# A change to a kernel

A Trainium2 kernel in raw Bass. Each change is traced through the code before it is run; then its result is given, and at the end why.

## The inputs

From the reference program:

~~~python
D_MODEL = 1024
BATCH = 1
SEQ = 256
DEPTH = 4
CHUNK = 64
N_MIXERS = 3
EPS = 1e-6
D_FF = 4 * D_MODEL
MEM_LEN = 256
X_HEADS = 4
X_HEAD_DIM = 256
X_WIDTH = X_HEADS * X_HEAD_DIM
SSM_D_INNER = 2 * D_MODEL
SSM_HEAD_DIM = 64
SSM_HEADS = SSM_D_INNER // SSM_HEAD_DIM
SSM_GROUPS = 8
SSM_HPG = SSM_HEADS // SSM_GROUPS
SSM_STATE = 128
SSM_CONV = 4
SSM_BC = SSM_GROUPS * SSM_STATE
SSM_CONV_DIM = SSM_D_INNER + 2 * SSM_BC
SSM_IN = SSM_D_INNER + SSM_CONV_DIM + SSM_HEADS + X_WIDTH
DIFF_HEADS = 8
DIFF_HEAD_DIM = 64
DIFF_V_DIM = 2 * DIFF_HEAD_DIM
DIFF_QK = DIFF_HEADS * 2 * DIFF_HEAD_DIM
DIFF_WIDTH = DIFF_HEADS * DIFF_V_DIM
DIFF_IN = 2 * DIFF_QK + DIFF_WIDTH + X_WIDTH
Q_BLOCK = 128
SGU_BLOCK = 128
SGU_GROUPS = 8
SGU_WIDTH = D_MODEL
SGU_GROUP_DIM = SGU_WIDTH // SGU_GROUPS
SGU_IN = 2 * SGU_WIDTH + X_WIDTH
N_SSM = (DEPTH + 2) // 3
N_DIFF = (DEPTH + 1) // 3
N_SGU = DEPTH // 3
kernel_name = 'hybrid_streaming_encoder_trunk'
~~~

The reference program's inputs, by name, type and shape:

~~~text
x: float32 [1, 256, 1024]
mem: float32 [1, 256, 1024]
norm_mix: float32 [4, 1024]
norm_ffn: float32 [4, 1024]
mem_norm: float32 [1024]
w_mem_kv: float32 [4, 1024, 2048]
xq_norm: float32 [4, 256]
xk_norm: float32 [4, 256]
w_ff1: float32 [4, 1024, 4096]
w_ff2: float32 [4, 4096, 1024]
w_in_ssm: float32 [2, 1024, 7200]
ssm_conv_w: float32 [2, 4, 4096]
ssm_conv_b: float32 [2, 4096]
ssm_dt_bias: float32 [2, 32]
ssm_a_log: float32 [2, 32]
ssm_d: float32 [2, 32]
ssm_gate_norm: float32 [2, 2048]
w_out_ssm: float32 [2, 3072, 1024]
w_in_diff: float32 [1, 1024, 4096]
diff_q_norm: float32 [1, 64]
diff_k_norm: float32 [1, 64]
diff_lq1: float32 [1, 64]
diff_lk1: float32 [1, 64]
diff_lq2: float32 [1, 64]
diff_lk2: float32 [1, 64]
diff_sub_norm: float32 [1, 128]
w_out_diff: float32 [1, 2048, 1024]
w_in_sgu: float32 [1, 1024, 3072]
sgu_v_norm: float32 [1, 1024]
sgu_w_s: float32 [1, 8, 128, 128]
sgu_b_s: float32 [1, 8, 128]
w_out_sgu: float32 [1, 2048, 1024]
~~~

## The kernel

This version passes the check below. Parts that the changes do not touch are left out, as marked.

~~~python
import math
from contextlib import ExitStack
import numpy as np
import concourse.bass as bass
from concourse import mybir
F32 = mybir.dt.float32
F32R = mybir.dt.float32r
I32 = mybir.dt.int32
ALU = mybir.AluOpType
ACT = mybir.ActivationFunctionType
AX = mybir.AxisListType
P = 128
D, SEQ, DEPTH, DFF = 1024, 256, 4, 4096
MEM = 256
TT = SEQ // P
XH, XD = 4, 256
DIN, SH, SG, SHD, SN, TAPS = 2048, 32, 8, 64, 128, 4
# ... lines 18 to 25 left out
UK = 2
UNIT = UK * COLS
RING = 4
AHEAD = 4
KIND = [i % 3 for i in range(DEPTH)]
SSM, DIFF, SGU = 0, 1, 2
# ... lines 32 to 35 left out
PC = {}
# ... lines 37 to 39 left out
    PC[_name] = _n
    _n += _w
NPC = _n
# ... lines 43 to 59 left out
        self.done = self.act = self.dve = 0
        self.before = []
# ... lines 62 to 71 left out
        self.done = plan.n_jobs
# ... lines 73 to 80 left out
class Plan:
    def __init__(self):
        self.steps, self.units, self.release = [], [], []
# ... lines 84 to 86 left out
        self.threads, self.parts, self.n = [], {}, {}
# ... lines 88 to 118 left out
        job = Job(self, (bank,), act, dve)
# ... lines 120 to 124 left out
    def spawn(self, thread, delay=0):
        entry = [delay, thread, len(self.units), None]
        self.threads.append(entry)
        if delay == 0:
            self.advance(entry)
# ... lines 130 to 154 left out
    def unit(self, form, src, weight, job, first, last, part, at=None, nf=0, then=None):
        u = len(self.units)
        self.units.append(weight)
        if last:
            job.finish(self)
            self.release.append(("job", job.done))
        else:
            self.n_used += 1
            self.release.append(("used", self.n_used))
        on = self.low_part_on(u)
        self.lo_on.append(on)
        self.n_lo[on] += 1
        self.lo_n.append(self.n_lo[on])
        self.work(1.06, 1.23 * on, 2.88 if form == "feat" else 2.72)
        self.step("mm", w=u, u=u, form=form, src=src, job=job, first=first, last=last, part=part, at=at, nf=nf)
# ... lines 170 to 172 left out
    def block(self, form, src, weight, col, job, then):
        for n in range(4):
            self.unit(form, src, (weight, n * UK, col), job, n == 0, n == 3, self.parts[src][n], ((2 * n, 2 * n + 1),) * 2,
# ... lines 176 to 180 left out
    def turn(self, src, m, dst, hi, lo, gain, ready):
        job = self.misc_job(True, True)
        self.step("turn", src=src, m=m, dst=dst, hi=hi, lo=lo, gain=gain, ready=ready, job=job)
        return job
    def sum_squares(self, src, nb, x_dve=0):
        self.step("ssq", src=src, nb=nb, n=self.count("ssq"), x_dve=x_dve, rms=self.n.get("rms", 0), rms_ffn=self.n.get("rms_ffn", 0))
    def rms(self, what):
        n = self.count("rms")
        self.step("rms", what=what, n=n, ssq=self.n["ssq"])
        return n
# ... lines 191 to 193 left out
    def row_norm(self, job, groups, r, dst, tile, gain):
        if self.turning:
            self.until(lambda: not self.turning)
        self.turning = True
        job.read_act(self)
        self.step("norm_sq", job=job, groups=groups, r=r)
        def rest():
# ... lines 201 to 204 left out
                self.step("norm_r", job=job, groups=groups, n=n, red=self.n["norm_red"])
            else:
                self.step("norm_r", job=job, groups=groups, n=n, red=0)
                yield 1
# ... lines 209 to 215 stand in the diff
            self.ready[dst, tile // 4] = tj.act
            self.turning = False
        self.spawn(rest())
    def normed(self, src, weight, col, groups, r, dst, n, gain):
        job = self.stream_job(True, True)
        self.block("nat", src, weight, col, job, lambda: self.row_norm(job, groups, r, dst, 4 * n, gain))
    def plain(self, form, src, weight, col, evac, **kw):
        job = self.stream_job(True, False)
        self.block(form, src, weight, col, job, lambda: self.evac(job, evac, **kw))
        return job
    def key(self, i, n):
        self.normed("mem", ("w_mem_kv", i), n * COLS, 2, ("m", self.r_m), "kT", n, ("xk", i))
    def value(self, i, n):
        self.v_act[n] = self.plain("nat", "mem", ("w_mem_kv", i), (2 + n) * COLS, "v", nb=n, r=("m", self.r_m))
    def query(self, i, weight, col, n, r):
        self.normed("hT", weight, col + n * COLS, 2, r, "qT", n, ("xq", i))
    def head(self, i, h):
        n = i * XH + h
        while ("kT", h // 2) not in self.ready or ("qT", h // 2) not in self.ready:
            yield 1
        qk = max(self.ready["kT", h // 2], self.ready["qT", h // 2])
        yield from self.in_order("x_turn", n - 1)
        job = self.misc_job(True, True, read=False)
# ... lines 239 to 243 left out
        yield 1, "x_norm"
        self.step("x_norm", n=n, job=job)
        yield 1, "x_turn"
        yield from self.in_order("x_turn", n)
        yield from self.in_order("x_out", n - 1)
        pT = self.misc_job(True, False)
        self.step("x_turn", n=n, job=pT)
        yield 1, "x_out"
        yield from self.in_order("x_out", n)
        while h // 2 not in self.v_act:
            yield 1
        job = self.misc_job(True, True)
        self.step("x_out", n=n, h=h, pT=pT.act, v=self.v_act[h // 2].act, job=job)
        self.parts["cross", h] = job
    def cross(self, i, spacing):
        for h in range(XH):
# ... lines 260 to 283 stand in the diff
            kind, l = KIND[i], count[KIND[i]]
            count[kind] += 1
            self.ready, self.v_act = {}, {}
            (self.ssm, self.diff, self.sgu)[kind](i, l)
# ... lines 288 to 298 stand in the diff
                yield 1
    def accumulators(self):
        a = Job(self, (2 * self.pair ^ 2, (2 * self.pair ^ 2) + 1), False, True)
        b = Job(self, (2 * self.pair, 2 * self.pair + 1), False, True)
        return a, b
    def into_x(self, a, b, last4, what, gain, scaled):
# ... lines 305 to 309 left out
        def first_turns():
            if what == "turn":
                self.parts["hT"] = []
                for m in range(2):
                    self.parts["hT"].append(self.turn("x", m, "hT", (2 * m, 2 * m + 1), (2 * m, 2 * m + 1), (gain[0], gain[1] + 2 * m),
                                                      ("dve_free", a.dve)))
        ua(a, 0, False, None)
# ... lines 317 to 322 stand in the diff
            yield 1
            for m in (2, 3):
                self.parts["hT"].append(self.turn("x", m, "hT", (2 * m, 2 * m + 1), (2 * m, 2 * m + 1), (gain[0], gain[1] + 2 * m),
                                                  ("dve_free", b.dve)))
            self.misc = (4, 5, 6, 7)
            self.sum_squares("x", 0, a.dve)
            yield 1
            self.sum_squares("x", 1, b.dve)
            if gain[0] == "norm_ffn":
                yield 1
# ... lines 333 to 348 stand in the diff
        name = (("w_out_ssm", "w_out_diff", "w_out_sgu")[kind], l)
        a, b = self.accumulators()
        def unit(n, job, nb, last, then):
            key, tile, at = order[n]
            self.until(lambda: key in self.parts)
            self.unit("nat", "act", (name, tile, nb * COLS), job, n == 0, last, self.parts[key], at, then=then)
        last = len(order) - 2
        for n in range(last):
            for nb, job in enumerate((a, b)):
                unit(n, job, nb, False, None)
        self.until(lambda: all(key in self.parts for key, _, _ in order) and not self.threads)
        self.misc = (4, 5)
        self.into_x(a, b, (lambda *s: unit(last, *s), lambda *s: unit(last + 1, *s)), "turn", ("norm_ffn", 8 * i), False)
        for key, _, _ in order:
            del self.parts[key]
    def ffn(self, i):
# ... lines 365 to 367 left out
        def relu2(job, b):
# ... lines 369 to 375 left out
            self.spawn(rest())
# ... lines 377 to 398 left out
        what, gain = "store", None
        if i + 1 < DEPTH:
            what, gain = ("scale", i + 1) if KIND[i + 1] == SSM else ("turn", ("norm_mix", 8 * (i + 1)))
        self.into_x(acc[0], acc[1], (lambda *s: unit(nblk - 1, 0, *s), lambda *s: unit(nblk - 1, 2, *s)), what, gain, True)
    def ssm(self, i, l):
# ... lines 404 to 413 left out
        job = self.misc_job(False, True, read=False)
        job.done = 0
# ... lines 416 to 445 left out
        ready = {}
# ... lines 447 to 487 left out
        for what, k in (("bc", 16), ("bc", 24), ("xs", 0), ("z", 0), ("xs", 1), ("bc", 20), ("z", 1), ("bc", 28), ("q", 0), ("xs", 2), ("z", 2),
                        ("xs", 3), ("q", 1), ("z", 3), ("v", 0), ("v", 1)):
# ... lines 490 to 503 left out
        mix = [(("mix", g), 2 * g, ((g, 8 + g),) * 2) for g in range(SG)]
# ... lines 505 to 516 left out
        job = self.misc_job(True, False)
        self.step("decay", n=l + 1, job=job)
        self.decay_act = job.act
    def diff(self, i, l):
# ... lines 521 to 565 left out
        for half in range(2):
# ... lines 567 to 578 left out
        mix = [(("mix", m), 2 * m, ((2 * m, 2 * m + 1), (8 + 2 * m, 9 + 2 * m))) for m in range(4)]
# ... lines 580 to 582 left out
    def sgu(self, i, l):
# ... lines 584 to 628 left out
        mix = [(("mix", m), 2 * m, ((2 * m, 2 * m + 1),) * 2) for m in range(4)]
        cross = [(("cross", h), 8 + 2 * h, ((CROSS0 + 2 * h, CROSS0 + 2 * h + 1),) * 2) for h in range(XH)]
        self.out_projection(i, l, SGU, mix + cross)
def bass_trunk(nc, A, out):
    plan = Plan()
    steps, NU = plan.steps, len(plan.units)
    ctx = ExitStack()
    with ctx:
# ... lines 637 to 652 left out
        memT = (sb("memT_hi", [P, 8, MEM], F32R), sb("memT_lo", [P, 8, MEM], F32R))
        kT = sb("kT", [P, 8, MEM])
        v = sb("v", [P, TT, D])
        raw = sb("raw", [P, RING, UNIT])
        w_hi_t = sb("w_hi_t", [P, RING, UNIT], F32R)
        w_lo_t = sb("w_lo_t", [P, RING, UNIT], F32R)
        mix = sb("mix", [P, TT, DIN])
        qT = sb("qT", [P, 8, SEQ])
        consts = sb("consts_sb", [P, NCN])
        pc = sb("percol_sb", [P, NPC])
# ... lines 663 to 681 left out
        dv = sb("dv", [P, TT, D], F32, o_act + 24 * SEQ * 4)
# ... lines 683 to 686 left out
        E = sb("E", [P, TT, HPG * P], F32, o_s2 + 4096)
# ... lines 688 to 691 left out
        sgain = sb("sgain", [P, D], F32, o_s2)
# ... lines 693 to 698 left out
        r_m, r_x, r_ff = stat(2), stat(2), stat(2)
# ... lines 700 to 711 left out
        ps = ctx.enter_context(nc.psum_tensor("ps", [P, 8, 512], F32))
        def sem(name):
            return ctx.enter_context(nc.semaphore(name))
        raw_in = [sem(f"raw_in{s}") for s in range(RING)]
# ... lines 716 to 722 stand in the diff
        red_new, rn_new, pool_chain = sem("red_new"), sem("rn_new"), sem("pool_chain")
        conv_in, conv_out = sem("conv_in"), sem("conv_out")
        dt_abs, dt_exp, adt_new = sem("dt_abs"), sem("dt_exp"), sem("adt_new")
        mv_new, m_new, xdt_new, xw_new, yg_new, yg_sq = [sem(n) for n in ("mv_new", "m_new", "xdt_new", "xw_new", "yg_new", "yg_sq")]
        gr_new, mix_new, x_pn = sem("gr_new"), sem("mix_new"), sem("x_pn")
# ... lines 728 to 734 stand in the diff
        dist = consts[:, CN["dist"]:CN["dist"] + 384]
        sgu_mask = consts[:, CN["sgu_mask"]:CN["sgu_mask"] + P]
        def col(name, k=0):
            return pc[:, PC[name] + k:PC[name] + k + 1]
        def src_view(name):
            return {"mem": mix[:, :, D:2 * D], "xn": mix[:, :, 0:D], "x": x[:, :, :], "mix": mix[:, :, :]}[name]
        T = {"memT": memT, "hT": hT, "act": actT}
        R = {"m": r_m, "x": r_x}
        def gains(step):
            g = step["gain"]
# ... lines 745 to 749 left out
        def turn_gains(step):
            name, i = step["gain"]
# ... lines 752 to 757 left out
            return [col("xk", 2 * i), col("xk", 2 * i + 1)]
        block = ctx.enter_context(nc.Block())
        @block.sync
        def _(sp):
# ... lines 762 to 785 stand in the diff
            low = [0]
            def link(ins):
                links[0] += 1
# ... lines 789 to 807 left out
            def lo_to(n):
                while low[0] < min(n, NU):
                    u = low[0]
                    if plan.lo_on[u] == 0:
                        pool.wait_ge(w_hi, u + 1)
                        for h in range(2):
                            c = slice(h * COLS, (h + 1) * COLS)
                            ins = pool.tensor_tensor(w_lo_t[:, u % RING, c], raw[:, u % RING, c], w_hi_t[:, u % RING, c].bitcast(F32), ALU.subtract)
                        ins.then_inc(w_lo[0], 1)
                    low[0] += 1
            for s in steps:
                k = s["kind"]
                lo_to(s["w"] + AHEAD if k == "mm" else s["w"] + AHEAD - 1)
                if k == "rms":
                    pool.wait_ge(sumsq, s["ssq"])
                    parts = (ss_mem if s["what"] == "mem" else ss_x).rearrange("p (t n) -> p t n", t=TT)
                    link(pool.tensor_tensor(ss, parts[:, :, 0], parts[:, :, 1], ALU.add))
                    rsqrt({"mem": r_m, "x": r_x}[s["what"]], ss, D).then_inc(r_new, 1)
# ... lines 826 to 832 left out
                elif k == "ssd_prep":
                    g = s["g"]
                    if g == 0:
                        pool.wait_ge(consts_in, 16)
                        pool.wait_ge(rows_in, 16)
                        pool.wait_ge(adt_new, s["l"] + 1)
                    else:
                        pool.wait_ge(job_done, s["done"])
# ... lines 841 to 853 left out
                elif k == "group_r":
                    pool.wait_ge({"yg_sq": yg_sq, "act_free": act_free, "sg_red": sg_red}[s["squares"][0]], s["squares"][1])
                    a, n = s["first"], s["count"]
                    rsqrt(r_y[:, a:a + n], ssy[:, a:a + n], {SSM: GW, DIFF: 2 * DHD, SGU: SGW}[s["what"]]).then_inc(gr_new, 1)
            lo_to(NU)
        @block.tensor
        def _(pe):
            def banks_free(job):
                for b in job.before:
                    if b.act:
                        pe.wait_ge(act_free, b.act)
                    if b.dve:
                        pe.wait_ge(dve_free, b.dve)
            def split(job):
                pe.wait_ge(act_free, job.act)
                pe.wait_ge(dve_free, job.dve)
            pe.wait_ge(ident_in, 16)
            for s in steps:
                k = s["kind"]
                if k == "mm":
                    job, u, first, last = s["job"], s["u"], s["first"], s["last"]
                    hi, lo = T[{"mem": "memT", "hT": "hT", "act": "act"}[s["src"]]]
# ... lines 876 to 883 left out
                    pe.wait_ge(w_lo[plan.lo_on[u]], plan.lo_n[u])
                    wh, wl = w_hi_t[:, u % RING, :], w_lo_t[:, u % RING, :]
                    if s["form"] == "nat":
                        for t in range(TT):
                            o = ps[:, job.banks[t], :]
                            tok = slice(t * P, (t + 1) * P)
                            for c in range(UK):
                                ah, al = hi[:, s["at"][0][c], tok], lo[:, s["at"][1][c], tok]
                                n = slice(c * COLS, (c + 1) * COLS)
# ... lines 893 to 898 stand in the diff
                            for f in range(4):
                                o = ps[:, job.banks[f // 2], (f % 2) * SEQ:(f % 2 + 1) * SEQ]
                                n = slice(c * COLS + f * P, c * COLS + (f + 1) * P)
                                pe.matmul(o, wh[:, n], ah, start=first and c == 0 and f % 2 == 0, stop=False, skip_group_check=True)
                                pe.matmul(o, wh[:, n], al, start=False, stop=False, skip_group_check=True)
                                mm = pe.matmul(o, wl[:, n], ah, start=False, stop=last and c == UK - 1, skip_group_check=True)
                    else:
                        o = ps[:, job.banks[0], 0:SEQ]
                        for kt in range(8):
                            n = slice(kt * P, (kt + 1) * P)
                            pe.matmul(o, wh[:, n], hi[:, kt, :], start=kt == 0, stop=False)
                            pe.matmul(o, wh[:, n], lo[:, kt, :], start=False, stop=False)
                            mm = pe.matmul(o, wl[:, n], hi[:, kt, :], start=False, stop=kt == 7)
                    mm.then_inc(w_used if plan.release[u][0] == "used" else job_done, 1)
                elif k == "turn":
                    banks_free(s["job"])
                    pe.wait_ge(ready_sems[s["ready"][0]], s["ready"][1])
                    src, m, b = src_view(s["src"]), s["m"], s["job"].banks[0]
                    for f in range(2):
                        for t in range(TT):
                            mm = pe.transpose(ps[:, b, f * SEQ + t * P:f * SEQ + (t + 1) * P], src[:, t, (2 * m + f) * P:(2 * m + f + 1) * P], ident)
                    mm.then_inc(job_done, 1)
                elif k == "nt_turn":
                    banks_free(s["job"])
                    pe.wait_ge(dve_free, s["nt"])
                    m, b = s["m"], s["job"].banks[0]
                    for f in range(2):
                        for t in range(TT):
                            mm = pe.transpose(ps[:, b, f * SEQ + t * P:f * SEQ + (t + 1) * P], nt[:, t, (2 * m + f) * P:(2 * m + f + 1) * P], ident)
                    mm.then_inc(job_done, 1)
                elif k == "dt_turn":
                    banks_free(s["job"])
                    pe.wait_ge(dve_free, s["dtT"])
                    for t in range(TT):
                        mm = pe.transpose(ps[:, s["job"].banks[0], t * SH:(t + 1) * SH], dtT[0:SH, t * P:(t + 1) * P], ident[0:SH, 0:SH])
                    mm.then_inc(job_done, 1)
                elif k == "decay":
                    banks_free(s["job"])
                    pe.wait_ge(consts_in, 16)
# ... lines 938 to 941 left out
                elif k == "xs_turn":
                    pe.wait_ge(conv_out, s["conv"])
                    for t, job in enumerate(s["jobs"]):
                        banks_free(job)
                        for f in range(4):
                            mm = pe.transpose(ps[:, job.banks[0], f * P:(f + 1) * P], xsT[:, f, t * P:(t + 1) * P], ident)
                        mm.then_inc(job_done, 1)
# ... lines 949 to 963 left out
                elif k == "ssd_b":
# ... lines 965 to 969 left out
                    for b in range(TT):
# ... lines 971 to 973 left out
                        for h in range(HPG):
                            c0 = h * P - (h % 2) * SHD
                            mm = pe.matmul(ps[:, job.banks[0], c0:c0 + P], E[:, b, h * P:(h + 1) * P],
                                           xdt[:, g % 2, b, (h // 2) * P:(h // 2 + 1) * P], start=True, stop=True, skip_group_check=True)
                        mm.then_inc(job_done, 1)
# ... lines 979 to 1010 left out
                elif k == "sgu_mix":
                    t, half, job = s["t"], s["half"], s["job"]
# ... lines 1013 to 1015 left out
                    for q in range(4):
                        g = 4 * half + q
                        mm = pe.matmul(ps[:, job.banks[0], q * P:(q + 1) * P], wsT[:, g, :],
                                       mix[:, t, D + g * P:D + (g + 1) * P], start=True, stop=True, skip_group_check=True)
                    mm.then_inc(job_done, 1)
                elif k == "x_score":
                    banks_free(s["job"])
                    pe.wait_ge(act_free, s["qk"])
                    for t in range(TT):
                        for c in range(2):
                            mm = pe.matmul(ps[:, s["job"].banks[0], t * MEM:(t + 1) * MEM], qT[:, 2 * s["h"] + c, t * P:(t + 1) * P],
                                           kT[:, 2 * s["h"] + c, :], start=c == 0, stop=c == 1, skip_group_check=True)
                    mm.then_inc(job_done, 1)
                elif k == "x_turn":
                    banks_free(s["job"])
                    pe.wait_ge(x_pn, s["n"] + 1)
                    p = xp[:, s["n"] % 2, :]
                    for c in range(2):
                        for t in range(TT):
                            mm = pe.transpose(ps[:, s["job"].banks[0], c * SEQ + t * P:c * SEQ + (t + 1) * P],
                                              p[:, t * MEM + c * P:t * MEM + (c + 1) * P], ident)
                    mm.then_inc(job_done, 1)
                elif k == "x_out":
# ... lines 1039 to 1042 left out
                    for c in range(2):
                        for mt in range(2):
                            e0 = s["h"] * XD + c * P
                            mm = pe.matmul(ps[:, s["job"].banks[0], c * SEQ:(c + 1) * SEQ], v[:, mt, e0:e0 + P],
                                           pT[:, mt * SEQ:(mt + 1) * SEQ], start=mt == 0, stop=mt == 1, skip_group_check=True)
                    mm.then_inc(job_done, 1)
        @block.scalar
        def _(act):
# ... lines 1051 to 1056 left out
            def cast_to(n):
                while cast[0] < min(n, NU):
                    u = cast[0]
                    act.wait_ge(raw_in[u % RING], 16 * (u // RING + 1))
                    if u >= RING:
                        kind, value = plan.release[u - RING]
                        act.wait_ge(w_used if kind == "used" else job_done, value)
                        act.wait_ge(w_lo[plan.lo_on[u - RING]], plan.lo_n[u - RING])
                    act.activation(w_hi_t[:, u % RING, :], raw[:, u % RING, :], ACT.Copy).then_inc(w_hi, 1)
# ... lines 1066 to 1068 left out
                    return lambda t: 1.0
                act.wait_ge(r_new, s["r"][1])
                return lambda t: R[s["r"][0]][:, t:t + 1]
            act.wait_ge(ident_in, 16)
# ... lines 1073 to 1083 stand in the diff
                elif k == "lam":
                    act.wait_ge(setup_done, 2)
                    act.activation(lam, lam, ACT.Exp).then_inc(expa_done, 1)
                elif k == "expa":
                    act.wait_ge(rows_in, 16)
                    act.activation(expa[:, :], rw[:, RW["a_log"] + SH * s["l"]:RW["a_log"] + SH * (s["l"] + 1)], ACT.Exp).then_inc(expa_done, 1)
# ... lines 1090 to 1096 stand in the diff
                            act.wait_ge(r_new, s["rms"])
                        act.wait_ge(r_ffn_new, s["rms_ffn"])
                        if s["x_dve"]:
                            act.wait_ge(dve_free, s["x_dve"])
                    c = slice(s["nb"] * COLS, (s["nb"] + 1) * COLS)
# ... lines 1102 to 1107 left out
                elif k == "turn":
                    job, hi, g = s["job"], T[s["dst"]][0], gains(s)
                    b = job.banks[0]
                    act.wait_ge(job_done, job.done)
# ... lines 1112 to 1114 left out
                elif k == "nt_turn":
                    dst = {"kT": kT, "qT": qT, "dq": dqT, "dk": dkT}[s["dst"]]
                    act.wait_ge(job_done, s["job"].done)
# ... lines 1118 to 1121 left out
                elif k == "norm_sq":
                    job = s["job"]
                    scale = scale_of(s)
                    act.wait_ge(job_done, job.done)
                    for t in range(TT):
                        if s["groups"] == 2:
                            for q in range(2):
                                c = slice(q * SEQ, (q + 1) * SEQ)
# ... lines 1130 to 1134 left out
                elif k == "evac":
                    job, e = s["job"], s["evac"]
                    c = slice(s["nb"] * COLS, (s["nb"] + 1) * COLS)
                    dst = {"v": v, "dv": dv, "z": mix, "gelu": mix}[e]
                    f = {"v": ACT.Copy, "dv": ACT.Copy, "z": ACT.Silu, "gelu": ACT.Gelu}[e]
                    scale = scale_of(s) if e != "z" else lambda t: 1.0
                    act.wait_ge(job_done, job.done)
# ... lines 1142 to 1144 left out
                elif k == "conv":
                    job, h = s["job"], s["half"]
                    dst = xsT if s["ft"] < 16 else bcT[:, s["ft"] - 16:s["ft"] - 12, :]
                    act.wait_ge(job_done, job.done)
# ... lines 1149 to 1153 left out
                elif k == "silu":
                    dst = xsT[:, :, :] if s["ft"] < 16 else bcT[:, s["ft"] - 16:s["ft"] - 12, :]
                    act.wait_ge(dve_free, s["dve"])
# ... lines 1157 to 1160 left out
                elif k == "decay":
                    act.wait_ge(job_done, s["job"].done)
                    act.activation(decay[:, :], ps[:, s["job"].banks[0], 0:2 * SH], ACT.Exp).then_inc(act_free, 1)
                elif k == "xs_turn":
                    for t, job in enumerate(s["jobs"]):
                        act.wait_ge(job_done, job.done)
                        act.activation(xs[:, t, s["k"] * COLS:(s["k"] + 1) * COLS], ps[:, job.banks[0], :], ACT.Copy).then_inc(act_free, 1)
                elif k == "ssd_a":
                    for b in range(TT):
                        job = s["jobs"]["S", b]
                        act.wait_ge(job_done, job.done)
                        act.activation(E[:, b, :], ps[:, job.banks[0], :], ACT.Exp).then_inc(act_free, 1)
                    act.wait_ge(job_done, s["jobs"]["B"].done)
                    act.activation(Bn[:, :], ps[:, s["jobs"]["B"].banks[0], 0:P], ACT.Copy).then_inc(act_free, 1)
                elif k == "ssd_b":
                    job = s["jobs"]["H"]
                    act.wait_ge(job_done, job.done)
# ... lines 1178 to 1187 left out
                elif k == "group_scale":
# ... lines 1189 to 1192 left out
                    ins.then_inc(mix_new, 1)
# ... lines 1194 to 1202 left out
                elif k == "d_turn":
                    act.wait_ge(job_done, s["job"].done)
                    act.activation(daT[:, :], ps[:, s["job"].banks[0], 0:384], ACT.Copy).then_inc(act_free, 1)
                elif k == "d_av":
                    h, job = s["h"], s["job"]
                    act.wait_ge(job_done, job.done)
# ... lines 1209 to 1216 left out
                elif k == "sgu_sq":
                    act.wait_ge(act_free, s["v_act"])
                    for t in range(TT):
                        c = slice(D + s["nb"] * COLS, D + (s["nb"] + 1) * COLS)
                        ins = act.activation(qT[:, 4 * s["nb"] + 2 * t:4 * s["nb"] + 2 * t + 2, :].rearrange("p a b -> p (a b)"), mix[:, t, c], ACT.Square)
                    ins.then_inc(sg_sq, 1)
                elif k == "x_exp":
                    n = s["n"]
                    act.wait_ge(dve_free, s["job"].dve)
# ... lines 1226 to 1230 left out
                elif k == "x_turn":
                    act.wait_ge(job_done, s["job"].done)
                    act.activation(xpT[:, s["n"] % 2, :], ps[:, s["job"].banks[0], :], ACT.Copy).then_inc(act_free, 1)
                elif k == "x_out":
                    act.wait_ge(job_done, s["job"].done)
                    t0 = CROSS0 + 2 * s["h"]
                    act.activation(act_hi[:, t0:t0 + 2, :].rearrange("p a b -> p (a b)"), ps[:, s["job"].banks[0], :], ACT.Copy).then_inc(act_free, 1)
                elif k == "relu2":
                    job, r = s["job"], rf[s["nf"] % 2]
                    act.wait_ge(job_done, job.done)
# ... lines 1241 to 1245 left out
                elif k == "ff_split":
                    act.wait_ge(dve_free, s["f"])
# ... lines 1248 to 1251 left out
        def _(dve):
# ... lines 1253 to 1262 left out
            def lo_to(n):
                while low[0] < min(n, NU):
                    u = low[0]
                    if plan.lo_on[u] == 1:
                        dve.wait_ge(w_hi, u + 1)
# ... lines 1268 to 1278 stand in the diff
                elif k == "lam":
                    dve.wait_ge(expa_done, s["n"])
                    link(dve.tensor_tensor(lam2, lam[:, 1:2], lam[:, 0:1], ALU.subtract))
                    link(dve.tensor_scalar(lam2, lam2, -LAMBDA_INIT, None, ALU.add))
                elif k == "lam_dot":
                    dve.wait_ge(rows_in, 16)
# ... lines 1285 to 1288 left out
                elif k == "rms_ffn":
                    dve.wait_ge(sumsq, s["ssq"])
                    link(dve.tensor_reduce(ss_f, ss_x.rearrange("p (t n) -> p t n", t=TT), AX.X, ALU.add))
                    link(dve.tensor_scalar(ss_f, ss_f, 1.0 / D, EPS, ALU.mult, ALU.add))
                    dve.reciprocal(r_ff, ss_f).then_inc(r_ffn_new, 1)
                elif k == "xn":
                    dve.wait_ge(r_new, s["rms"])
                    for t in range(TT):
                        ins = dve.tensor_scalar(mix[:, t, 0:D], x[:, t, :], r_x[:, t:t + 1], None, ALU.mult)
                    ins.then_inc(xn_new, 1)
                elif k == "turn":
# ... lines 1300 to 1308 left out
                    ins.then_inc(dve_free, 1)
# ... lines 1310 to 1313 left out
                elif k == "norm_mul":
# ... lines 1315 to 1326 left out
                    ins.then_inc(dve_free, 1)
                elif k == "conv":
                    job, h = s["job"], s["half"]
# ... lines 1330 to 1341 left out
                    if h:
                        ins.then_inc(dve_free, 1)
                elif k == "dt":
                    dve.wait_ge(job_done, s["job"].done)
                    dve.tensor_copy(dtT[0:SH, :], ps[0:SH, s["job"].banks[0], 0:SEQ]).then_inc(dve_free, 1)
                elif k == "dt_turn":
                    dve.wait_ge(rows_in, 16)
                    dve.wait_ge(job_done, s["job"].done)
                    raw_dt, acc, big = dts[0], dts[5], dts[6]
                    bias = rw[:, RW["dt_bias"] + SH * s["l"]:RW["dt_bias"] + SH * (s["l"] + 1)].unsqueeze(1).to_broadcast([P, TT, SH])
                    dve.tensor_tensor(heads(acc, TT), heads(ps[:, s["job"].banks[0], 0:2 * SH], TT), bias, ALU.add).then_inc(dve_free, 1)
                    dve.wait_ge(dve_free, s["job"].dve)
# ... lines 1354 to 1372 left out
                elif k == "ssd_a":
                    for b in range(TT):
                        jc = s["jobs"]["C", b]
                        dve.wait_ge(job_done, jc.done)
                        dve.tensor_tensor(cbm[:, b, :], ps[:, jc.banks[0], 0:P], upto, ALU.mult).then_inc(dve_free, 1)
                elif k == "ssd_m":
# ... lines 1379 to 1383 left out
                    for b in range(TT):
                        jc, js = s["jobs"]["C", b], s["jobs"]["S", b]
                        dve.wait_ge(dve_free, jc.dve)
# ... lines 1387 to 1389 left out
                elif k == "ssd_b":
                    g, jobs = s["g"], s["jobs"]
                    for b in range(TT):
                        c = xs[:, b, g * GW:(g + 1) * GW]
                        job = jobs["Y", b]
                        dve.wait_ge(job_done, job.done)
                        y = ps[:, job.banks[0], :].rearrange("p (h c) -> p h c", h=HPG)[:, :, 0:SHD]
                        dve.tensor_tensor(heads(c), y, heads(c), ALU.add).then_inc(dve_free, 1)
                        dve.wait_ge(dve_free, job.dve)
                elif k == "ssd_o":
                    g, job = s["g"], s["job"]
                    dve.wait_ge(job_done, job.done)
                    dve.tensor_tensor(heads(yo[:, :]), heads(ps[:, job.banks[0], 0:GW]),
                                      over(decay[:, SH + HPG * g:SH + HPG * (g + 1)], HPG, SHD), ALU.mult).then_inc(dve_free, 1)
                    dve.wait_ge(dve_free, job.dve)
# ... lines 1405 to 1411 left out
                elif k == "o_scale":
# ... lines 1413 to 1417 left out
                    ins.then_inc(mix_new, 1)
                elif k == "d_score":
                    h = s["h"]
                    dve.wait_ge(consts_in, 16)
                    for m, job in enumerate(s["jobs"]):
                        dve.wait_ge(job_done, job.done)
                        ins = dve.scalar_tensor_tensor(out=dS[:, h % 2, m, :], in0=dist, scalar=2.0 ** -(h + 1), in1=ps[:, job.banks[0], 0:384],
                                                       op0=ALU.mult, op1=ALU.add)
                        ins.then_inc(dve_free, 1)
                        dve.wait_ge(dve_free, job.dve)
# ... lines 1428 to 1430 left out
                elif k == "d_norm":
# ... lines 1432 to 1438 left out
                    parts = [(0, slice(0, P)), (1, slice(P, 384))]
                    for t, c in parts:
                        ins = dve.tensor_scalar(a1[:, c], a1[:, c], drs[:, 2 * t + 1:2 * t + 2], None, ALU.mult)
                    link(ins)
                    for t, c in parts:
                        ins = dve.scalar_tensor_tensor(out=a0[:, c], in0=a0[:, c], scalar=drs[:, 2 * t:2 * t + 1], in1=a1[:, c], op0=ALU.mult, op1=ALU.add)
                    ins.then_inc(d_a, 1)
                elif k == "sgu_mask":
                    dve.wait_ge(consts_in, 16)
# ... lines 1448 to 1454 left out
                elif k == "sgu_scale":
                    t, nb = s["t"], s["nb"]
                    dve.wait_ge(gr_new, s["gn"])
                    for q in range(4):
                        c = slice(nb * COLS + q * P, nb * COLS + (q + 1) * P)
                        vv, a = mix[:, t, D + c.start:D + c.stop], 8 * nb + 4 * t + q
# ... lines 1461 to 1463 left out
                elif k == "sgu_mix":
                    t, half, job = s["t"], s["half"], s["job"]
                    dve.wait_ge(act_free, s["u_act"])
                    dve.wait_ge(job_done, job.done)
                    for q in range(4):
                        g = 4 * half + q
                        u = mix[:, t, g * P:(g + 1) * P]
                        ins = dve.scalar_tensor_tensor(out=u, in0=ps[:, job.banks[0], q * P:(q + 1) * P], scalar=col("b_s", g), in1=u,
                                                       op0=ALU.add, op1=ALU.mult)
                    ins.then_inc(dve_free, 1)
                elif k == "x_score":
                    n = s["n"]
                    dve.wait_ge(job_done, s["job"].done)
                    q = 2 * (n % 2)
                    dve.tensor_reduce(xnb[:, q:q + 2], ps[:, s["job"].banks[0], :].rearrange("p (t m) -> p t m", t=TT), AX.X, ALU.max,
                                      negate=True).then_inc(dve_free, 1)
                elif k == "x_norm":
# ... lines 1481 to 1486 stand in the diff
                        ins = dve.tensor_scalar(p, p, xrs[:, t:t + 1], None, ALU.mult)
                    ins.then_inc(x_pn, 1)
                elif k == "x_out":
                    dve.wait_ge(act_free, s["job"].act)
                    t0 = CROSS0 + 2 * s["h"]
                    dve.tensor_tensor(act_lo[:, t0:t0 + 2, :].rearrange("p a b -> p (a b)"), ps[:, s["job"].banks[0], :],
                                      act_hi[:, t0:t0 + 2, :].rearrange("p a b -> p (a b)").bitcast(F32), ALU.subtract).then_inc(dve_free, 1)
                elif k == "relu2":
# ... lines 1495 to 1499 left out
                    ins.then_inc(dve_free, 1)
# ... lines 1501 to 1503 left out
                    dve.tensor_tensor(act_lo[:, t0:t0 + 4, :].rearrange("p a b -> p (a b)"), rf[s["nf"] % 2][:, :],
                                      act_hi[:, t0:t0 + 4, :].rearrange("p a b -> p (a b)").bitcast(F32), ALU.subtract).then_inc(ff_lo, 1)
                elif k == "x_add":
# ... lines 1507 to 1520 stand in the diff
def constants():
    c = np.zeros((P, NCN), np.float32)
    k, n = np.arange(P)[:, None], np.arange(P)[None, :]
# ... lines 1524 to 1533 left out
def kernel(**inputs):
    import concourse.bacc as _bacc
    from concourse.bass_utils import run_bass_kernel_spmd as _run
# ... lines 1537 to 1539 left out
    for u, (w, k, c) in enumerate(units):
# ... lines 1541 to 1545 left out
    percol = np.concatenate(
        [columns(a[n]) for n in ("norm_mix", "norm_ffn", "mem_norm", "xq_norm", "xk_norm", "ssm_conv_w", "ssm_conv_b", "ssm_gate_norm")]
# ... lines 1548 to 1550 left out
    arrays = {
        "x": a["x"], "mem": a["mem"], "wstream": stream, "percol": np.ascontiguousarray(percol), "rows": rows,
# ... lines 1553 to 1561 left out
~~~

## The check

Each version is built for the chip and then run in the instruction-level simulator with its race detector on. The run must end, and the outputs must be finite and agree with the reference within bounds. A version can fail by a data race, a semaphore race, a deadlock, NaN or inf, wrong values, a read of memory that it has not written, or a refusal by the build. The simulator fills memory that was never written with NaN and refuses most reads of bytes that still belong to an earlier tile.

## Change 1, to the kernel above

~~~diff
--- before.py
+++ after.py
@@ -209,7 +209,7 @@
             yield 1
             job.read_dve(self)
             self.step("norm_mul", job=job, groups=groups, r=r, n=n)
-            yield 1
+            yield 2
             for m in range(2):
                 tj = self.misc_job(True, False)
                 self.step("nt_turn", m=m, nt=job.dve, dst=dst, tile=tile + 2 * m, gain=gain, job=tj)
@@ -260,24 +260,18 @@
             self.spawn(self.head(i, h))
             yield spacing
     def build(self):
-        self.turning, self.ready, self.v_act = False, {}, {}
+        self.turning, self.ready, self.v_act, self.x_halves = False, {}, {}, (0, 0)
         self.parts["mem"] = []
         for m in range(4):
-            self.parts["mem"].append(self.turn("mem", m, "memT", (2 * m, 2 * m + 1), (2 * m, 2 * m + 1), ("mem_norm", 2 * m), ("mem_in", 16)))
+            self.parts["mem"].append(self.turn("mem", m, "memT", (2 * m, 2 * m + 1), (2 * m, 2 * m + 1), ("mem_norm", 2 * m), (f"mem_in{m}", 16)))
             self.steps[-1]["w"] = m - AHEAD + 1
         self.step("setup")
+        for nb in range(2):
+            self.sum_squares("mem", nb)
+        self.r_m = self.rms("mem")
         def start():
-            yield 1
-            for nb in range(2):
-                self.sum_squares("mem", nb)
-            yield 1
-            self.r_m = self.rms("mem")
-            self.sum_squares("x", 0)
-            yield 1
-            self.sum_squares("x", 1)
-            yield 1
+            yield 2
             yield from self.x_norm(0)
-        self.r_m = 1
         self.spawn(start())
         count = {SSM: 0, DIFF: 0, SGU: 0}
         for i in range(DEPTH):
@@ -288,11 +282,13 @@
             self.ffn(i)
         assert not self.threads
     def x_norm(self, i):
+        for nb in range(2):
+            self.sum_squares("x", nb, self.x_halves[nb])
         r = self.rms("x")
         n = self.count("xn")
-        yield 1
+        yield 2
         self.step("xn", n=n, rms=r)
-        yield 1
+        yield 2
         for m in range(4):
             self.parts["hT"].append(self.turn("xn", m, "hT", (2 * m, 2 * m + 1), (2 * m, 2 * m + 1), ("norm_mix", 8 * i + 2 * m), ("xn_new", n)))
             if m % 2:
@@ -317,6 +313,8 @@
         ub(a, 0, True, lambda: added(a, 0))
         ua(b, 1, False, first_turns)
         ub(b, 1, True, lambda: added(b, 1))
+        if what == "store":
+            self.steps[-2]["tail"] = self.steps[-1]["tail"] = True
         self.pair = b.banks[0] // 2
         self.x_halves = (a.dve, b.dve)
         def rest():
@@ -333,16 +331,12 @@
                 self.rms_ffn()
             else:
                 self.rms("x")
-        def scale_first(i):
-            for nb in range(2):
-                self.sum_squares("x", nb, self.x_halves[nb])
-            yield from self.x_norm(i)
         if what == "turn":
             self.r_x = self.n["rms"] + 1
             self.spawn(rest())
         elif what == "scale":
             self.parts["hT"] = []
-            self.spawn(scale_first(gain))
+            self.spawn(self.x_norm(gain))
         else:
             self.step("store")
     def out_projection(self, i, l, kind, order):
@@ -716,7 +710,9 @@
         w_hi, w_used = sem("w_hi"), sem("w_used")
         w_lo = [sem("w_lo_pool"), sem("w_lo_dve")]
         job_done, act_free, dve_free = sem("job_done"), sem("act_free"), sem("dve_free")
-        mem_in, ident_in, pc_in, consts_in, rows_in, x_in, stored = [sem(n) for n in ("mem_in", "ident_in", "pc_in", "consts_in", "rows_in", "x_in", "stored")]
+        ident_in, gain_in, pc_in, consts_in, rows_in, x_in, stored = [sem(n) for n in ("ident_in", "gain_in", "pc_in", "consts_in", "rows_in", "x_in", "stored")]
+        mem_in = [sem(f"mem_in{m}") for m in range(4)]
+        tail_done, tail_added = sem("tail_done"), sem("tail_added")
         act_chain, dve_chain = sem("act_chain"), sem("dve_chain")
         setup_done, expa_done = sem("setup_done"), sem("expa_done")
         sumsq, r_new, r_ffn_new, xn_new = sem("sumsq"), sem("r_new"), sem("r_ffn_new"), sem("xn_new")
@@ -728,7 +724,7 @@
         d_nb, d_p, d_a = sem("d_nb"), sem("d_p"), sem("d_a")
         ff_hi, ff_lo = sem("ff_hi"), sem("ff_lo")
         sg_in, sg_w, sg_sq, sg_red, sg_v = sem("sg_in"), sem("sg_w"), sem("sg_sq"), sem("sg_red"), sem("sg_v")
-        ready_sems = {"mem_in": mem_in, "xn_new": xn_new, "mix_new": mix_new, "dve_free": dve_free}
+        ready_sems = {"mem_in0": mem_in[0], "mem_in1": mem_in[1], "mem_in2": mem_in[2], "mem_in3": mem_in[3], "xn_new": xn_new, "mix_new": mix_new, "dve_free": dve_free}
         ident = consts[:, CN["ident"]:CN["ident"] + P]
         upto = consts[:, CN["upto"]:CN["upto"] + P]
         after = consts[:, CN["after"]:CN["after"] + P]
@@ -762,24 +758,37 @@
             half = D // 2
             m_in = A["mem"].rearrange("a (t p) d -> p (a t) d", p=P)
             x_rows = A["x"].rearrange("a (t p) d -> p (a t) d", p=P)
+            def mem_part(m):
+                c = slice(m * 2 * P, (m + 1) * 2 * P)
+                sp.dma_start(mix[:, :, D + c.start:D + c.stop], m_in[:, :, c]).then_inc(mem_in[m], 16)
+            def weights(u):
+                sp.dma_start(raw[:, u % RING, :], A["wstream"][u]).then_inc(raw_in[u % RING], 16)
+            g = slice(PC["mem_norm"], PC["mem_norm"] + 8)
+            mem_part(0)
             sp.dma_start(consts[:, 0:P], A["consts"][:, 0:P]).then_inc(ident_in, 16)
-            sp.dma_start(mix[:, :, D:2 * D], m_in).then_inc(mem_in, 16)
-            sp.dma_start(raw[:, 0, :], A["wstream"][0]).then_inc(raw_in[0], 16)
-            sp.dma_start(pc[:, :], A["percol"]).then_inc(pc_in, 16)
-            for u in range(1, RING):
-                sp.dma_start(raw[:, u, :], A["wstream"][u]).then_inc(raw_in[u], 16)
+            sp.dma_start(pc[:, g], A["percol"][:, g]).then_inc(gain_in, 16)
+            weights(0)
+            mem_part(1)
+            weights(1)
+            mem_part(2)
+            mem_part(3)
+            weights(2)
             sp.dma_start(x[:, :, :], x_rows).then_inc(x_in, 16)
+            weights(3)
+            sp.dma_start(pc[:, 0:g.start], A["percol"][:, 0:g.start]).then_inc(pc_in, 16)
+            sp.dma_start(pc[:, g.stop:NPC], A["percol"][:, g.stop:NPC]).then_inc(pc_in, 16)
             sp.dma_start(rw[:, :], A["rows"].partition_broadcast(P)).then_inc(rows_in, 16)
             sp.dma_start(consts[:, P:], A["consts"][:, P:]).then_inc(consts_in, 16)
             for u in range(RING, NU):
                 sp.wait_ge(w_lo[plan.lo_on[u - RING]], plan.lo_n[u - RING])
-                sp.dma_start(raw[:, u % RING, :], A["wstream"][u]).then_inc(raw_in[u % RING], 16)
+                weights(u)
             x_out = out.rearrange("a (t p) d -> p (a t) d", p=P)
-            for nb, dve in enumerate(plan.x_halves):
-                c = slice(nb * half, (nb + 1) * half)
-                sp.wait_ge(dve_free, dve)
-                sp.dma_start(x_out[:, :, c], x[:, :, c]).then_inc(stored, 16)
-            sp.wait_ge(stored, 32)
+            sp.wait_ge(dve_free, plan.x_halves[0])
+            sp.dma_start(x_out[:, :, 0:half], x[:, :, 0:half]).then_inc(stored, 16)
+            for t in range(TT):
+                sp.wait_ge(tail_added, t + 1)
+                sp.dma_start(x_out[:, t, half:D], x[:, t, half:D]).then_inc(stored, 16)
+            sp.wait_ge(stored, 48)
         @block.gpsimd
         def _(pool):
             links = [0]
@@ -893,6 +902,8 @@
                                 pe.matmul(o, ah, wh[:, n], start=first and c == 0, stop=False)
                                 pe.matmul(o, ah, wl[:, n], start=False, stop=False)
                                 mm = pe.matmul(o, al, wh[:, n], start=False, stop=last and c == UK - 1)
+                            if s.get("tail") and t == 0:
+                                mm.then_inc(tail_done, 1)
                     elif s["form"] == "feat":
                         for c in range(UK):
                             ah, al = hi[:, s["at"][0][c], :], lo[:, s["at"][1][c], :]
@@ -1073,11 +1084,13 @@
             act.activation(junk[:, 0:P], ident, ACT.Copy).then_inc(act_chain, 1)
             links[0] += 1
             act.wait_ge(act_chain, links[0])
-            act.wait_ge(pc_in, 16)
+            act.wait_ge(gain_in, 16)
             for s in steps:
                 k = s["kind"]
                 cast_to(s["w"] + AHEAD if k == "mm" else s["w"] + AHEAD - 1)
-                if k == "sgu_load":
+                if k == "setup":
+                    act.wait_ge(pc_in, 32)
+                elif k == "sgu_load":
                     act.wait_ge(ff_lo, s["nf"])
                     act.dma_start(wsT[:, :, :], A["sgu_wT"]).then_inc(sg_in, 16)
                     act.dma_start(sgain[:, :], A["sgu_gain"].partition_broadcast(P)).then_inc(sg_in, 16)
@@ -1090,7 +1103,8 @@
                 elif k == "ssq":
                     sums = ss_mem if s["src"] == "mem" else ss_x
                     if s["src"] == "mem":
-                        act.wait_ge(mem_in, 16)
+                        act.wait_ge(mem_in[2 * s["nb"]], 16)
+                        act.wait_ge(mem_in[2 * s["nb"] + 1], 16)
                     else:
                         act.wait_ge(x_in, 16)
                         if s["rms"] > 1:
@@ -1268,11 +1282,12 @@
                         dve.tensor_tensor(w_lo_t[:, u % RING, :], raw[:, u % RING, :], w_hi_t[:, u % RING, :].bitcast(F32), ALU.subtract)\
                             .then_inc(w_lo[1], 1)
                     low[0] += 1
-            dve.wait_ge(pc_in, 16)
+            dve.wait_ge(gain_in, 16)
             for s in steps:
                 k = s["kind"]
                 lo_to(s["w"] + AHEAD if k == "mm" else s["w"] + AHEAD - 1)
                 if k == "setup":
+                    dve.wait_ge(pc_in, 32)
                     link(dve.tensor_scalar(gq8, col("dq"), DHD ** -0.5, None, ALU.mult))
                     link(dve.tensor_scalar(gx16[:, :], pc[:, PC["xq"]:PC["xq"] + 8], XD ** -0.5, None, ALU.mult))
                     link(dve.tensor_scalar(gsub, col("dsub"), 1.0 - LAMBDA_INIT, None, ALU.mult))
@@ -1481,6 +1496,8 @@
                     n = s["n"]
                     q = 2 * (n % 2)
                     dve.wait_ge(act_free, s["job"].act)
+                    if n:
+                        dve.wait_ge(x_pn, n)
                     link(dve.reciprocal(xrs[:, :], xsum[:, q:q + 2]))
                     for t in range(TT):
                         p = xp[:, n % 2, t * MEM:(t + 1) * MEM]
@@ -1507,14 +1524,23 @@
                     job = s["job"]
                     if s["r"]:
                         dve.wait_ge(r_ffn_new, s["r"])
-                    dve.wait_ge(job_done, job.done)
+                    tail = s.get("tail")
+                    if not tail:
+                        dve.wait_ge(job_done, job.done)
                     for t in range(TT):
+                        if tail and t == 0:
+                            dve.wait_ge(tail_done, 1)
+                        elif tail:
+                            dve.wait_ge(job_done, job.done)
                         c = x[:, t, s["nb"] * COLS:(s["nb"] + 1) * COLS]
                         if s["r"]:
                             ins = dve.scalar_tensor_tensor(out=c, in0=ps[:, job.banks[t], :], scalar=r_ff[:, t:t + 1], in1=c, op0=ALU.mult, op1=ALU.add)
                         else:
                             ins = dve.tensor_tensor(c, ps[:, job.banks[t], :], c, ALU.add)
-                    ins.then_inc(dve_free, 1)
+                        if tail:
+                            ins.then_inc(tail_added, 1)
+                    if not tail:
+                        ins.then_inc(dve_free, 1)
             lo_to(NU)
 def columns(a):
     return np.ascontiguousarray(a.reshape(-1, P).T)
~~~

### Trace

1. The hunks in order.
 - `row_norm`: `yield 1` becomes `yield 2` before the `nt_turn` steps.
 - `build`: `x_halves` starts at (0, 0). Each mem turn is ready on its own `mem_in{m}`. The mem `ssq` and `rms` steps follow `setup` directly, and `start` yields 2.
 - `x_norm`: it now emits the two x `ssq` steps, and its gaps become 2.
 - `into_x`: the last two steps get `tail` when `what == "store"`, and `scale_first` goes.
 - Semaphores: `mem_in` becomes four, and `gain_in`, `tail_done` and `tail_added` are new.
 - `sync`: the initial loads are split and reordered, and the second half of x is stored per t.
 - PE: `tail_done` is incremented after t == 0.
 - Scalar: it waits on `gain_in` at the start and `pc_in` at `setup`, and its mem `ssq` waits on two parts.
 - Vector: the same gain and setup waits, an `x_pn` wait in `x_norm`, and the tail path in `x_add`.

2. Mem parts. `mem_part(m)` writes `mix[:, :, D+256m : D+256m+256]` and adds 16 to `mem_in[m]`. Turn m reads view columns `(2m+f)*P` for f = 0, 1, which are 256m to 256m+255. Turn 0 reads 0–255 and turn 3 reads 768–1023. `ssq` nb = 0 covers 0–511 and waits on parts 0 and 1; nb = 1 waits on parts 2 and 3. Each semaphore has a single DMA and a wait for the full 16, which the Trainium skill names as the value at which all data has landed. `ready_sems` holds all four names. This closes.

3. `pc` columns. Is a gain read before its load? The list in `kernel` puts `norm_mix`, `norm_ffn`, then `mem_norm`, so with DEPTH = 4 the slice g starts at 64 if `PC` follows it, and neither remainder is empty. The three DMAs cover all of NPC without overlap. Before `setup` only the mem turns are planned, with gain `("mem_norm", 2 * m)`, inside g, behind `gain_in` 16. At `setup` both scalar and vector wait for `pc_in` 32, the sum of both remaining DMAs, so no partial count can pass. Later `col(...)` readers on those engines follow. PE operands printed do not use `pc`. This closes.

4. Can the start-up order block? SP issues every initial load before its first `wait_ge`, which is in the loop from u = RING. Turn m has `w = m - 3`, so a non-mm step casts to m: 0, 1, 2, 3. Scalar casts units 0 to 2 by m = 3, needing `raw_in[0..2]`, all unconditional. The pool's mem `rms` at w = 0 calls `lo_to(3)`, needing `w_hi` of at most 3, which scalar supplies before its `ssq` steps. The `rms` then waits for `sumsq` 2, given by the two mem `ssq` steps just ahead of it. No cycle forms.

5. x normalisation timing. Is `hT` ready late? Old `start` yielded four times before `x_norm`, then 1 and 1: turns after 6 units. New: 2 + 2 + 2 = 6. For layer 3 the turns move from 2 to 4 units after the spawn, still no later than layer 0's. KIND[3] is SSM, the same function as layer 0, so its first use of `hT` follows the same plan; the lines that start it are left out, but the layer 0 delay is the longer one. `x_halves` is (0, 0) at layer 0, so `x_dve` is 0 and the wait is skipped; at layer 3 it is set to `(a.dve, b.dve)` before the spawn, so both halves wait for their adds.

6. Counts for those steps. `ssq` order is mem, mem, x, x. At the first x `ssq`, `rms` is 1, so the `> 1` wait is skipped; mem and x use separate sums `ss_mem` and `ss_x`. The returned r_m is 1, the constant it replaces. The x `rms` takes `self.n["ssq"]` after both additions. `xn` waits for `r_new` of that `rms`. This closes.

7. `row_norm` with the longer gap. Could a later `norm_mul` overwrite `nt` before PE has read it? The next row norm cannot emit `norm_sq` until `turning` is False, which comes after both `nt_turn` steps. Scalar runs each `nt_turn` with `act.wait_ge(job_done, s["job"].done)`, so it passes only after the PE transposes. Its following `norm_sq` feeds `norm_r`, and `norm_mul` depends on that. The length of the gap does not enter this chain. `head` also loops until `ready` contains its keys.

8. The tail marking. `ub(b, 1, True, ...)` issues the last `mm`, and its `then` adds the `x_add`, so `steps[-2]` and `steps[-1]` should be that pair. The body of `added` and the end of `unit` are left out; other threads have nothing visible to add there, since every `act` part of the last block is already made.

9. The tail on PE and vector. The `tail_done` line stands inside the t loop after the c loop, so it hangs on t = 0's final matmul with `stop=True`. The t = 1 final matmul still increments `job_done`. Vector waits for `tail_done` 1, reads `job.banks[0]`, then waits for `job_done` and reads `job.banks[1]`. While it reads the first, PE writes the second; the PSUM page of the Trainium skill says collisions arise on the same bank and quadrant, so two different banks are safe. It also says matmuls complete in program order, so the increment covers t = 0's group.

10. The final store. `tail_added` is raised to 1 after t = 0 and 2 after t = 1, only by vector. SP waits for 1, stores `x[:, 0, 512:1024]`, then 2 and t = 1. With nb = 1 and COLS = 512 the add writes exactly those columns. The first half still waits for `dve_free` at a.dve, which its own `x_add` supplies. The lost `dve_free` increment belongs to b.dve; it is the last one planned, and its only reader, the old second-half store, is gone. `stored` receives 3 × 16 = 48, the awaited value.

11. `x_norm` on vector. For n = 0 no wait; for n = 1 it waits for `x_pn` 1; for n = 15 for 15. Head n passes `in_order("x_turn", n - 1)` before its score, so n earlier `x_norm` steps precede it on this queue. The wait orders the reuse of `xrs` and cannot hang.

12. The riskiest new access is vector's read of bank 0 during PE's last t = 1 matmuls, closed by `tail_done` on the t = 0 stop matmul and the bank split. The remaining doubt is the hidden bookkeeping around `steps[-2]`. No fault is met on the printed lines; the forecast is a pass.

Verdict before the run: it passes the check (chance of passing: 84 in 100).

### Result

The version passed the check. It also gave the right result on a Trainium2 chip.

## Why change 1 passed

A near version failed with a data race:

~~~text
RaceCondition: Single-core race (core 0)
WRITE(stats_66) without proper synchronization with prior op READ(stats_66) which is DVE instruction #654, but this WRITE is only synchronized with DVE instructions through #653.
Prior Instruction I-20790 : DVE TensorScalarPtr wait:S[dve_chain]>=94 out=[dt.float32@xp_78_set+512:[[1024, 128], [1, 256]]] in=[dt.float32@xp_78_set+512:[[1024, 128], [1, 256]], dt.float32@stats_66_set+90:[[264, 128], [1, 1]]] op0=AluOpType.mult reverse0=False op1=AluOpType.bypass reverse1=False apply_transpose=False is_tensor_scalar_addr=False is_scalar_tensor_tensor=False is_tensor_tensor_scan=False negate_second_output=False 
[cut]
~~~

From that version to this one:

~~~diff
--- before.py
+++ after.py
@@ -1497,4 +1497,6 @@
                     q = 2 * (n % 2)
                     dve.wait_ge(act_free, s["job"].act)
+                    if n:
+                        dve.wait_ge(x_pn, n)
                     link(dve.reciprocal(xrs[:, :], xsum[:, q:q + 2]))
                     for t in range(TT):
~~~

The weak point is `xrs`, one buffer that every head's `x_norm` reuses, while `xp` alternates by `n % 2`. Head n writes it with `link(dve.reciprocal(xrs[:, :], ...))`, and two `tensor_scalar` multiplies read it. Only the t = 1 multiply increments `x_pn`; t = 0 increments nothing.

The near version lacked only `if n: dve.wait_ge(x_pn, n)`. Its message names as the prior read DVE #654, a multiply into `xp` at +512 (slot 1, t = 0, so an odd head) that reads one `stats_66` column. The new write was synchronized only through #653, likely the linked reciprocal. The writer is cut; it is likely the next head's reciprocal. Its other wait, `act_free` for its own `x_exp`, did not cover #654.

With the added wait, head n needs n increments, so head n-1's t = 1 multiply has completed, and t = 0, earlier on the same queue, with it. The deciding rule comes from the message: queue order on one engine did not count as synchronization for this reuse. The Vector page warns likewise for read-after-write; it gives no measurement of this write-after-read.

The starting kernel passed without the wait. No printed line there orders the reuse directly; likely its step order put a wait on work after `x_pn` in between. The near version on a chip: not run.

The trace in hindsight. The forecast was right. Step 11 decided it: "The wait orders the reuse of `xrs`" is the pair that the near version's message points to, though the trace did not say what would happen without the wait and ranked another access as riskiest. No step's conclusion is plainly false, but one reason in step 11 does not hold. Head n calls `in_order("x_turn", n)` just ahead of its own `x_turn`, so that call can require only the heads before n, and `in_order("x_turn", n - 1)` only those before n - 1; it does not by itself give the n earlier `x_norm` steps that step 11 drew from it. Step 11's "cannot hang" rested on `in_order`, whose body is left out; the passing run settles that the wait is met. Step 8 rested on the left-out `added` and the end of `unit`, and step 3 on the left-out `PC` list; the pass settles these for this program.

To carry over. When steps of a software pipeline are moved, check each single-buffered scratch reused on one Vector queue: the next write needs a wait or an explicit drain that covers the last read, including reads by instructions that increment nothing themselves.
